# A change to a kernel

A Trainium2 kernel in Tile. Each change is traced through the code before it is run; then its result is given, and at the end why.

## The reference

~~~python
import numpy as np
def setup_inputs():
    batch, seq_len, hidden_dim = 8, 1024, 1024
    intermediate_dim = 4 * hidden_dim
    return {
        "x": np.random.randn(batch, seq_len, hidden_dim).astype(np.float32),
        "w_gate": np.random.randn(hidden_dim, intermediate_dim).astype(np.float32),
        "w_up": np.random.randn(hidden_dim, intermediate_dim).astype(np.float32),
        "w_down": np.random.randn(intermediate_dim, hidden_dim).astype(np.float32),
    }
def reference(x: np.ndarray, w_gate: np.ndarray, w_up: np.ndarray, w_down: np.ndarray) -> np.ndarray:
    gate = x @ w_gate
    up = x @ w_up
    gate = 0.5 * gate * (1 + np.tanh(np.sqrt(2 / np.pi) * (gate + 0.044715 * gate ** 3)))
    h = gate * up
    return (h @ w_down).astype(np.float32)
import numpy as _np_drawn
_drawn = setup_inputs
def setup_inputs():
    _np_drawn.random.seed(177362081)
    return _drawn()
~~~

## The kernel

This version passes the check below.

~~~python
from contextlib import ExitStack
import concourse.bass as bass
import concourse.tile as tile
from concourse import bass_utils, mybir
from concourse._compat import with_exitstack
from concourse.masks import make_identity
FP32 = mybir.dt.float32
BF16 = mybir.dt.bfloat16
@with_exitstack
def kernel_body(
    ctx: ExitStack,
    tc: tile.TileContext,
    x: bass.AP,
    w_gate: bass.AP,
    w_up: bass.AP,
    w_down: bass.AP,
    out: bass.AP,
):
    nc = tc.nc
    x2 = x.flatten_outer_dims()
    out2 = out.flatten_outer_dims()
    M, K = x2.shape
    _, I = w_gate.shape
    H = w_down.shape[1]
    P = 128
    KC = K // P
    IC = I // P
    MT = 512
    NB = 256
    HT = 512
    n_mt = M // MT
    n_nb = I // NB
    n_ns = NB // P
    n_hh = H // HT
    n_m128 = MT // P
    wg_v = w_gate.rearrange("(kc k) n -> k kc n", k=P)
    wu_v = w_up.rearrange("(kc k) n -> k kc n", k=P)
    wd_v = w_down.rearrange("(nc n) h -> n nc h", n=P)
    wg_bf = nc.dram_tensor("geglu_wg_bf", (P, KC, I), BF16, kind="Internal").ap()
    wu_bf = nc.dram_tensor("geglu_wu_bf", (P, KC, I), BF16, kind="Internal").ap()
    const_pool = ctx.enter_context(tc.tile_pool(name="const", bufs=1))
    identity = const_pool.tile([P, P], BF16)
    make_identity(nc, identity)
    wd_pool = ctx.enter_context(tc.tile_pool(name="wd", bufs=1))
    wds_pool = ctx.enter_context(tc.tile_pool(name="wdstage", bufs=1))
    xT_pool = ctx.enter_context(tc.tile_pool(name="xT", bufs=2))
    xld_pool = ctx.enter_context(tc.tile_pool(name="xld", bufs=5))
    xbf_pool = ctx.enter_context(tc.tile_pool(name="xbf", bufs=5))
    wstage_pool = ctx.enter_context(tc.tile_pool(name="wstage", bufs=2))
    wbf_pool = ctx.enter_context(tc.tile_pool(name="wbf", bufs=2))
    hT_pool = ctx.enter_context(tc.tile_pool(name="hT", bufs=1))
    tmp_pool = ctx.enter_context(tc.tile_pool(name="tmp", bufs=4))
    out_pool = ctx.enter_context(tc.tile_pool(name="outsb", bufs=4))
    psum_pool = ctx.enter_context(tc.tile_pool(name="psum", bufs=2, space=bass.MemoryType.PSUM))
    tpsum_pool = ctx.enter_context(tc.tile_pool(name="tpsum", bufs=2, space=bass.MemoryType.PSUM))
    wd_b = wd_pool.tile([P, IC, H], BF16)
    WDC = 4
    for c in range(IC // WDC):
        wd_f = wds_pool.tile([P, WDC, H], FP32, tag="wdf")
        nc.sync.dma_start(out=wd_f, in_=wd_v[:, c * WDC:(c + 1) * WDC, :])
        nc.any.tensor_copy(out=wd_b[:, c * WDC:(c + 1) * WDC, :], in_=wd_f)
    for mi in range(n_mt):
        m0 = mi * MT
        xT_sb = xT_pool.tile([P, KC, MT], BF16, tag="xT")
        xbs = []
        for mm in range(MT // P):
            x_tile = xld_pool.tile([P, K], FP32, tag="xld")
            nc.sync.dma_start(out=x_tile, in_=x2[m0 + mm * P:m0 + (mm + 1) * P, :])
            xb_tile = xbf_pool.tile([P, K], BF16, tag="xbf")
            nc.any.tensor_copy(out=xb_tile, in_=x_tile)
            xbs.append(xb_tile)
        for kc in range(KC):
            tp = tpsum_pool.tile([P, MT], BF16, tag="tps")
            for mm in range(MT // P):
                nc.tensor.transpose(
                    tp[:, mm * P:(mm + 1) * P],
                    xbs[mm][:, kc * P:(kc + 1) * P],
                    identity,
                )
            nc.any.tensor_copy(out=xT_sb[:, kc, :], in_=tp)
        hT_sb = hT_pool.tile([P, IC, MT], BF16, tag="hTsb")
        for nb in range(n_nb):
            nsl = slice(nb * NB, (nb + 1) * NB)
            if mi == 0:
                wg_f = wstage_pool.tile([P, KC, NB], FP32, tag="wsf")
                nc.sync.dma_start(out=wg_f, in_=wg_v[:, :, nsl])
                wg_b = wbf_pool.tile([P, KC, NB], BF16, tag="wgb")
                nc.any.tensor_copy(out=wg_b, in_=wg_f)
                nc.sync.dma_start(out=wg_bf[:, :, nsl], in_=wg_b)
                wu_f = wstage_pool.tile([P, KC, NB], FP32, tag="wsf")
                nc.sync.dma_start(out=wu_f, in_=wu_v[:, :, nsl])
                wu_b = wbf_pool.tile([P, KC, NB], BF16, tag="wub")
                nc.any.tensor_copy(out=wu_b, in_=wu_f)
                nc.sync.dma_start(out=wu_bf[:, :, nsl], in_=wu_b)
            else:
                wg_b = wbf_pool.tile([P, KC, NB], BF16, tag="wgb")
                nc.sync.dma_start(out=wg_b, in_=wg_bf[:, :, nsl])
                wu_b = wbf_pool.tile([P, KC, NB], BF16, tag="wub")
                nc.sync.dma_start(out=wu_b, in_=wu_bf[:, :, nsl])
            for ns in range(n_ns):
                ncidx = nb * n_ns + ns
                pg = psum_pool.tile([P, MT], FP32, tag="pg")
                pu = psum_pool.tile([P, MT], FP32, tag="pu")
                for kc in range(KC):
                    nc.tensor.matmul(
                        pg,
                        wg_b[:, kc, ns * P:(ns + 1) * P],
                        xT_sb[:, kc, :],
                        start=(kc == 0),
                        stop=(kc == KC - 1),
                    )
                for kc in range(KC):
                    nc.tensor.matmul(
                        pu,
                        wu_b[:, kc, ns * P:(ns + 1) * P],
                        xT_sb[:, kc, :],
                        start=(kc == 0),
                        stop=(kc == KC - 1),
                    )
                gl = tmp_pool.tile([P, MT], BF16, tag="gl")
                nc.scalar.activation(
                    gl, pg, mybir.ActivationFunctionType.Gelu_apprx_tanh
                )
                nc.vector.tensor_tensor(
                    hT_sb[:, ncidx, :], gl, pu, mybir.AluOpType.mult
                )
        for m128 in range(n_m128):
            for hh in range(n_hh):
                po = psum_pool.tile([P, HT], FP32, tag="po")
                for ncidx in range(IC):
                    nc.tensor.matmul(
                        po,
                        hT_sb[:, ncidx, m128 * P:(m128 + 1) * P],
                        wd_b[:, ncidx, hh * HT:(hh + 1) * HT],
                        start=(ncidx == 0),
                        stop=(ncidx == IC - 1),
                    )
                ot = out_pool.tile([P, HT], FP32, tag="ot")
                nc.any.tensor_copy(out=ot, in_=po)
                mm0 = m0 + m128 * P
                nc.sync.dma_start(
                    out=out2[mm0:mm0 + P, hh * HT:(hh + 1) * HT], in_=ot
                )
_INS = ['x', 'w_gate', 'w_up', 'w_down']
_OUTS = [((8, 1024, 1024), 'float32')]
def kernel(**inputs):
    import numpy as _np
    import concourse.bacc as _bacc
    import concourse.tile as _tile
    from concourse import mybir as _mybir
    from concourse.bass_utils import run_bass_kernel_spmd as _run
    nc = _bacc.Bacc("TRN2", target_bir_lowering=False, num_devices=1)
    arrays, args = {}, []
    for name in _INS:
        a = _np.ascontiguousarray(inputs[name])
        if a.dtype.kind in "iu":
            a = a.astype(_np.int64)
        arrays[f"in_{name}_dram"] = a
        args.append(nc.dram_tensor(f"in_{name}_dram", a.shape, _mybir.dt.from_np(a.dtype), kind="ExternalInput").ap())
    for i, (shape, dtype) in enumerate(_OUTS):
        dt = _mybir.dt.from_np(_np.dtype(dtype))
        args.append(nc.dram_tensor(f"out_{i}_dram", shape, dt, kind="ExternalOutput").ap())
    with _tile.TileContext(nc) as tc:
        kernel_body(tc, *args)
    r = _run(nc, [arrays], core_ids=[0])
    got = tuple(r.results[0][f"out_{i}_dram"] for i in range(len(_OUTS)))
    return got[0]
~~~

## The check

Each version is built for the chip and then run in the instruction-level simulator with its race detector on. The run must end, and the outputs must be finite and agree with the reference within bounds. A version can fail by a data race, a semaphore race, a deadlock, NaN or inf, wrong values, a read of memory that it has not written, or a refusal by the build. The simulator fills memory that was never written with NaN and refuses most reads of bytes that still belong to an earlier tile. Tile gives a tile its slot at its first write; tiles of one tag take their slots in the order in which the code first writes them, while other ready work may be reordered; a deadlock over slots is found when the kernel is built.

## Change 1, to the kernel above

~~~diff
--- before.py
+++ after.py
@@ -3,9 +3,15 @@
 import concourse.tile as tile
 from concourse import bass_utils, mybir
 from concourse._compat import with_exitstack
-from concourse.masks import make_identity
 FP32 = mybir.dt.float32
-BF16 = mybir.dt.bfloat16
+FP16 = mybir.dt.float16
+ADD = mybir.AluOpType.add
+SUB = mybir.AluOpType.subtract
+MUL = mybir.AluOpType.mult
+GELU = mybir.ActivationFunctionType.Gelu_apprx_tanh
+COPY = mybir.ActivationFunctionType.Copy
+HSC = 1.0 / 16.0
+OSC = 16.0
 @with_exitstack
 def kernel_body(
     ctx: ExitStack,
@@ -19,128 +25,333 @@
     nc = tc.nc
     x2 = x.flatten_outer_dims()
     out2 = out.flatten_outer_dims()
+    P = 128
     M, K = x2.shape
-    _, I = w_gate.shape
+    I = w_gate.shape[1]
     H = w_down.shape[1]
-    P = 128
-    KC = K // P
-    IC = I // P
-    MT = 512
-    NB = 256
-    HT = 512
-    n_mt = M // MT
-    n_nb = I // NB
-    n_ns = NB // P
-    n_hh = H // HT
-    n_m128 = MT // P
-    wg_v = w_gate.rearrange("(kc k) n -> k kc n", k=P)
-    wu_v = w_up.rearrange("(kc k) n -> k kc n", k=P)
+    TOK = 1024
+    MH = 512
+    HH = H // 2
+    KH = K // P // 2
+    NPASS = M // TOK
+    NP = I // P // 2
+    G = MH // P
+    WSRC = 3
+    w_v = [w.rearrange("(kc k) n -> k kc n", k=P) for w in (w_gate, w_up)]
     wd_v = w_down.rearrange("(nc n) h -> n nc h", n=P)
-    wg_bf = nc.dram_tensor("geglu_wg_bf", (P, KC, I), BF16, kind="Internal").ap()
-    wu_bf = nc.dram_tensor("geglu_wu_bf", (P, KC, I), BF16, kind="Internal").ap()
-    const_pool = ctx.enter_context(tc.tile_pool(name="const", bufs=1))
-    identity = const_pool.tile([P, P], BF16)
-    make_identity(nc, identity)
-    wd_pool = ctx.enter_context(tc.tile_pool(name="wd", bufs=1))
-    wds_pool = ctx.enter_context(tc.tile_pool(name="wdstage", bufs=1))
-    xT_pool = ctx.enter_context(tc.tile_pool(name="xT", bufs=2))
-    xld_pool = ctx.enter_context(tc.tile_pool(name="xld", bufs=5))
-    xbf_pool = ctx.enter_context(tc.tile_pool(name="xbf", bufs=5))
-    wstage_pool = ctx.enter_context(tc.tile_pool(name="wstage", bufs=2))
-    wbf_pool = ctx.enter_context(tc.tile_pool(name="wbf", bufs=2))
-    hT_pool = ctx.enter_context(tc.tile_pool(name="hT", bufs=1))
-    tmp_pool = ctx.enter_context(tc.tile_pool(name="tmp", bufs=4))
-    out_pool = ctx.enter_context(tc.tile_pool(name="outsb", bufs=4))
-    psum_pool = ctx.enter_context(tc.tile_pool(name="psum", bufs=2, space=bass.MemoryType.PSUM))
-    tpsum_pool = ctx.enter_context(tc.tile_pool(name="tpsum", bufs=2, space=bass.MemoryType.PSUM))
-    wd_b = wd_pool.tile([P, IC, H], BF16)
-    WDC = 4
-    for c in range(IC // WDC):
-        wd_f = wds_pool.tile([P, WDC, H], FP32, tag="wdf")
-        nc.sync.dma_start(out=wd_f, in_=wd_v[:, c * WDC:(c + 1) * WDC, :])
-        nc.any.tensor_copy(out=wd_b[:, c * WDC:(c + 1) * WDC, :], in_=wd_f)
-    for mi in range(n_mt):
-        m0 = mi * MT
-        xT_sb = xT_pool.tile([P, KC, MT], BF16, tag="xT")
-        xbs = []
-        for mm in range(MT // P):
-            x_tile = xld_pool.tile([P, K], FP32, tag="xld")
-            nc.sync.dma_start(out=x_tile, in_=x2[m0 + mm * P:m0 + (mm + 1) * P, :])
-            xb_tile = xbf_pool.tile([P, K], BF16, tag="xbf")
-            nc.any.tensor_copy(out=xb_tile, in_=x_tile)
-            xbs.append(xb_tile)
-        for kc in range(KC):
-            tp = tpsum_pool.tile([P, MT], BF16, tag="tps")
-            for mm in range(MT // P):
-                nc.tensor.transpose(
-                    tp[:, mm * P:(mm + 1) * P],
-                    xbs[mm][:, kc * P:(kc + 1) * P],
-                    identity,
+    xh = nc.dram_tensor("x_half", (M, K), FP16, kind="Internal").ap()
+    wop = [
+        nc.dram_tensor(f"w_ops{i}", (NP, P, 4096), FP16, kind="Internal").ap()
+        for i in range(2)
+    ]
+    wdop = nc.dram_tensor("wd_ops", (14, P, 8, HH), FP16, kind="Internal").ap()
+    const = ctx.enter_context(tc.tile_pool(name="const", bufs=1))
+    ring = ctx.enter_context(tc.tile_pool(name="ring", bufs=6))
+    tmp = ctx.enter_context(tc.tile_pool(name="tmp", bufs=14))
+    psum = ctx.enter_context(
+        tc.tile_pool(name="psum", bufs=8, space=bass.MemoryType.PSUM)
+    )
+    xq = {
+        n: const.tile([P, KH, MH], FP16, name=f"x_{n}")
+        for n in ("b11", "b12", "b21", "b22", "t1", "t2", "t3", "t4")
+    }
+    hq = {
+        n: const.tile([P, NP, MH], FP16, name=f"h_{n}")
+        for n in ("a11", "a12", "a21", "a22", "s3")
+    }
+    ctx.enter_context(tc.manual_schedule())
+    def cast_x(p):
+        r = slice(p * TOK, (p + 1) * TOK)
+        nc.gpsimd.dma_start(out=xh[r, :], in_=x2[r, :])
+    def transpose_x(p):
+        for n, kh, mh in (("b11", 0, 0), ("b21", 1, 0), ("b12", 0, 1), ("b22", 1, 1)):
+            r0 = p * TOK + mh * MH
+            nc.sync.dma_start_transpose(
+                out=xq[n], in_=xh[r0 : r0 + MH, kh * MH : (kh + 1) * MH]
+            )
+    def sums_x():
+        t = nc.vector.tensor_tensor
+        t(xq["t1"], xq["b12"], xq["b11"], SUB)
+        t(xq["t2"], xq["b22"], xq["t1"], SUB)
+        t(xq["t3"], xq["b22"], xq["b12"], SUB)
+        t(xq["t4"], xq["b21"], xq["t2"], SUB)
+    chunks = {}
+    def raw(c):
+        return c[:, 0:2048].rearrange("p (k n) -> p k n", n=2 * P)
+    def ssum(c):
+        return c[:, 2048:4096].rearrange("p (s k n) -> p s k n", s=4, k=KH)
+    def load_w(p, i):
+        if i >= NP:
+            p, i = p + 1, i - NP
+        if p >= NPASS:
+            return
+        for w in range(2):
+            c = ring.tile([P, 4096], FP16, tag="ring", name="wc")
+            chunks[p, i, w] = c
+            if from_source(p, i):
+                nc.gpsimd.dma_start(
+                    out=raw(c), in_=w_v[w][:, :, i * 2 * P : (i + 1) * 2 * P]
                 )
-            nc.any.tensor_copy(out=xT_sb[:, kc, :], in_=tp)
-        hT_sb = hT_pool.tile([P, IC, MT], BF16, tag="hTsb")
-        for nb in range(n_nb):
-            nsl = slice(nb * NB, (nb + 1) * NB)
-            if mi == 0:
-                wg_f = wstage_pool.tile([P, KC, NB], FP32, tag="wsf")
-                nc.sync.dma_start(out=wg_f, in_=wg_v[:, :, nsl])
-                wg_b = wbf_pool.tile([P, KC, NB], BF16, tag="wgb")
-                nc.any.tensor_copy(out=wg_b, in_=wg_f)
-                nc.sync.dma_start(out=wg_bf[:, :, nsl], in_=wg_b)
-                wu_f = wstage_pool.tile([P, KC, NB], FP32, tag="wsf")
-                nc.sync.dma_start(out=wu_f, in_=wu_v[:, :, nsl])
-                wu_b = wbf_pool.tile([P, KC, NB], BF16, tag="wub")
-                nc.any.tensor_copy(out=wu_b, in_=wu_f)
-                nc.sync.dma_start(out=wu_bf[:, :, nsl], in_=wu_b)
             else:
-                wg_b = wbf_pool.tile([P, KC, NB], BF16, tag="wgb")
-                nc.sync.dma_start(out=wg_b, in_=wg_bf[:, :, nsl])
-                wu_b = wbf_pool.tile([P, KC, NB], BF16, tag="wub")
-                nc.sync.dma_start(out=wu_b, in_=wu_bf[:, :, nsl])
-            for ns in range(n_ns):
-                ncidx = nb * n_ns + ns
-                pg = psum_pool.tile([P, MT], FP32, tag="pg")
-                pu = psum_pool.tile([P, MT], FP32, tag="pu")
-                for kc in range(KC):
-                    nc.tensor.matmul(
-                        pg,
-                        wg_b[:, kc, ns * P:(ns + 1) * P],
-                        xT_sb[:, kc, :],
-                        start=(kc == 0),
-                        stop=(kc == KC - 1),
-                    )
-                for kc in range(KC):
-                    nc.tensor.matmul(
-                        pu,
-                        wu_b[:, kc, ns * P:(ns + 1) * P],
-                        xT_sb[:, kc, :],
-                        start=(kc == 0),
-                        stop=(kc == KC - 1),
-                    )
-                gl = tmp_pool.tile([P, MT], BF16, tag="gl")
-                nc.scalar.activation(
-                    gl, pg, mybir.ActivationFunctionType.Gelu_apprx_tanh
+                nc.sync.dma_start(out=c, in_=wop[w][i])
+    def from_source(p, i):
+        return p < 2 or (p == 2 and i < NP // 2)
+    def keeps(p, i):
+        return (p == 1 and i >= NP // 2) or (p == 2 and i < NP // 2)
+    def sums_w(p, i, w):
+        if i >= NP:
+            p, i = p + 1, i - NP
+        if p >= NPASS or not from_source(p, i):
+            return
+        c = chunks[p, i, w]
+        r, s = raw(c), ssum(c)
+        a11, a12 = r[:, 0:KH, 0:P], r[:, KH : 2 * KH, 0:P]
+        a21, a22 = r[:, 0:KH, P : 2 * P], r[:, KH : 2 * KH, P : 2 * P]
+        t = nc.vector.tensor_tensor
+        t(s[:, 0], a21, a22, ADD)
+        t(s[:, 1], s[:, 0], a11, SUB)
+        t(s[:, 2], a11, a21, SUB)
+        t(s[:, 3], a12, s[:, 1], SUB)
+        if keeps(p, i):
+            nc.sync.dma_start(out=wop[w][i], in_=c)
+    def wd_load(q):
+        st = hq["s3"].rearrange("p a b -> p (a b)")[:, 0:4096]
+        nc.gpsimd.dma_start(
+            out=st.rearrange("p (t h) -> p t h", t=4), in_=wd_v[:, 4 * q : 4 * q + 4, :]
+        )
+    def wd_views():
+        f = hq["s3"].rearrange("p a b -> p (a b)")
+        st = f[:, 0:4096].rearrange("p (j e h) -> p j e h", j=2, e=2)
+        tt = f[:, 4096:8192].rearrange("p (v j h) -> p v j h", v=4, j=2)
+        b11, b12 = st[:, :, 0, 0:HH], st[:, :, 0, HH : 2 * HH]
+        b21, b22 = st[:, :, 1, 0:HH], st[:, :, 1, HH : 2 * HH]
+        return tt, b11, b12, b21, b22
+    def wd_sums(k):
+        tt, b11, b12, b21, b22 = wd_views()
+        t = nc.vector.tensor_tensor
+        if k == 0:
+            t(tt[:, 1], b12, b11, SUB)
+        elif k == 1:
+            t(tt[:, 0], b22, tt[:, 1], SUB)
+        elif k == 2:
+            t(tt[:, 2], b22, b12, SUB)
+        else:
+            t(tt[:, 3], b21, tt[:, 0], SUB)
+    def wd_store(q):
+        tt, b11, b12, b21, b22 = wd_views()
+        nb, o = q // 4, 2 * (q % 4)
+        def dst(v):
+            return wdop[2 * v + nb, :, o : o + 2, :]
+        for v, src in (
+            (0, b11), (1, b21), (5, b22),
+            (2, tt[:, 0]), (3, tt[:, 1]), (4, tt[:, 2]), (6, tt[:, 3]),
+        ):
+            nc.sync.dma_start(out=dst(v), in_=src)
+    dchunks = {}
+    def load_d(p, k):
+        if k >= 14:
+            return
+        c = ring.tile([P, 8, HH], FP16, tag="ring", name="dc")
+        dchunks[p, k] = c
+        nc.sync.dma_start(out=c, in_=wdop[k])
+    SEQ = [
+        ("P1", 0), ("P1", 1), ("P5", 0), ("P6", 0), ("P6", 1), ("P5", 1), ("P7", 0),
+        ("P7", 1), ("P2", 0), ("P4", 0), ("P4", 1), ("P2", 1), ("P3", 0), ("P3", 1),
+    ]
+    def w_operand(c, name):
+        r, s = raw(c), ssum(c)
+        return {
+            "P1": lambda k: r[:, k, 0:P],
+            "P2": lambda k: r[:, KH + k, 0:P],
+            "P4": lambda k: r[:, KH + k, P : 2 * P],
+            "P5": lambda k: s[:, 0, k],
+            "P6": lambda k: s[:, 1, k],
+            "P7": lambda k: s[:, 2, k],
+            "P3": lambda k: s[:, 3, k],
+        }[name]
+    X_OPERAND = {
+        "P1": "b11", "P2": "b21", "P3": "b22", "P4": "t4", "P5": "t1", "P6": "t2", "P7": "t3",
+    }
+    pending = []
+    def pair(p, i, extra):
+        bank = {}
+        t = {}
+        def tl(n):
+            t[n] = tmp.tile([P, MH], FP32, tag="tmp", name="t")
+            return t[n]
+        def product(name, w):
+            b = {"P1": "a", "P6": "a", "P7": "a", "P4": "a", "P5": "b", "P3": "b", "P2": "c"}[name]
+            first = name in ("P1", "P5", "P2")
+            if first:
+                bank[b, w] = psum.tile([P, MH], FP32, tag="ps", name=f"ps_{b}{w}")
+            ps = bank[b, w]
+            lhs = w_operand(chunks[p, i, w], name)
+            rhs = xq[X_OPERAND[name]]
+            for k in range(KH):
+                nc.tensor.matmul(
+                    ps, lhs(k), rhs[:, k, :],
+                    start=(first and k == 0), stop=(k == KH - 1),
+                    skip_group_check=True,
                 )
-                nc.vector.tensor_tensor(
-                    hT_sb[:, ncidx, :], gl, pu, mybir.AluOpType.mult
-                )
-        for m128 in range(n_m128):
-            for hh in range(n_hh):
-                po = psum_pool.tile([P, HT], FP32, tag="po")
-                for ncidx in range(IC):
-                    nc.tensor.matmul(
-                        po,
-                        hT_sb[:, ncidx, m128 * P:(m128 + 1) * P],
-                        wd_b[:, ncidx, hh * HT:(hh + 1) * HT],
-                        start=(ncidx == 0),
-                        stop=(ncidx == IC - 1),
-                    )
-                ot = out_pool.tile([P, HT], FP32, tag="ot")
-                nc.any.tensor_copy(out=ot, in_=po)
-                mm0 = m0 + m128 * P
-                nc.sync.dma_start(
-                    out=out2[mm0:mm0 + P, hh * HT:(hh + 1) * HT], in_=ot
-                )
+        def snap(n, w):
+            nc.scalar.activation(tl((n, w)), bank["a", w], COPY, scale=1.0 if w == 0 else HSC)
+        def add(n, b, w):
+            o = t[n, w]
+            if w == 0:
+                nc.vector.tensor_tensor(o, bank[b, w], o, ADD)
+            else:
+                nc.vector.scalar_tensor_tensor(o, bank[b, w], HSC, o, MUL, ADD)
+        def gelu(n):
+            nc.scalar.activation(t[n, 0], t[n, 0], GELU)
+        def prod(n, h):
+            nc.gpsimd.tensor_tensor(hq[h][:, i, :], t[n, 1], t[n, 0], MUL)
+        def h21():
+            nc.vector.scalar_tensor_tensor(
+                hq["a21"][:, i, :], bank["a", 1], HSC, t["gl21"], MUL, MUL
+            )
+        def gelu21():
+            nc.scalar.activation(tl("gl21"), bank["a", 0], GELU)
+        after = {
+            1: [lambda: snap("s1", 0)],
+            2: [lambda: snap("s1", 1)],
+            4: [lambda: snap("s2", 0)],
+            5: [lambda: snap("s2", 1)],
+            7: [lambda: snap("s3", 0)],
+            8: [lambda: snap("s3", 1), lambda: add("s3", "b", 0)],
+            9: [lambda: gelu("s3"), lambda: add("s3", "b", 1), lambda: add("s1", "c", 0)],
+            10: [gelu21, lambda: prod("s3", "a22"), lambda: gelu("s1")],
+            11: [h21],
+            12: [lambda: add("s1", "c", 1)],
+            13: [lambda: prod("s1", "a11"), lambda: add("s2", "b", 0)],
+            14: [lambda: add("s2", "b", 1)],
+        }
+        for k, (name, w) in enumerate(SEQ, 1):
+            product(name, w)
+            if k == 1:
+                for f in pending:
+                    f()
+                pending.clear()
+            for f in after.get(k, ()):
+                f()
+            for f in extra.get(k, ()):
+                f()
+        pending.extend([lambda: gelu("s2"), lambda: prod("s2", "a12")])
+    def gate_up(p):
+        for i in range(NP):
+            extra = {k: [] for k in range(1, 15)}
+            extra[1].append(lambda i=i: load_w(p, i + 2) if i + 2 < NP else None)
+            if i + 1 < NP:
+                extra[3].append(lambda i=i: sums_w(p, i + 1, 0))
+                extra[5].append(lambda i=i: sums_w(p, i + 1, 1))
+            if p == 0:
+                q, odd = divmod(i, 2)
+                if not odd:
+                    extra[2].append(lambda q=q: wd_load(q))
+                else:
+                    for k in range(4):
+                        extra[6 + k // 2].append(lambda k=k: wd_sums(k))
+                    extra[8].append(lambda q=q: wd_store(q))
+            if i == 4 and p + 1 < NPASS:
+                extra[2].append(lambda: cast_x(p + 1))
+            if i >= NP - 2:
+                extra[10].append(lambda i=i: load_d(p, 2 * (i - NP + 2)))
+                extra[12].append(lambda i=i: load_d(p, 2 * (i - NP + 2) + 1))
+            pair(p, i, extra)
+    DSEQ = ["P1", "P2", "P6", "P5", "P7", "P3", "P4"]
+    D_OPERAND = {
+        "P1": "a11", "P2": "a12", "P6": "a11", "P5": "a21", "P7": "s3", "P3": "a12", "P4": "a22",
+    }
+    def down(p):
+        bank = {}
+        t = {}
+        todo = []
+        def tl(n):
+            t[n] = tmp.tile([P, HH], FP32, tag="tmp", name="o")
+            return t[n]
+        def store(n, g, mh, hh):
+            r0 = p * TOK + mh * MH + g * P
+            nc.sync.dma_start(out=out2[r0 : r0 + P, hh * HH : (hh + 1) * HH], in_=t[n, g])
+        def snap(n, g):
+            nc.scalar.activation(tl((n, g)), bank["a", g], COPY, scale=OSC)
+        def add(n, b, g):
+            nc.vector.scalar_tensor_tensor(t[n, g], bank[b, g], OSC, t[n, g], MUL, ADD)
+        def hsum(o, a, b, op, r):
+            s = slice(4 * r, 4 * r + 4)
+            nc.vector.tensor_tensor(hq[o][:, s, :], hq[a][:, s, :], hq[b][:, s, :], op)
+        sums = {}
+        for r in range(4):
+            sums["P1", 0, r] = [("s3", "a11", "a21", SUB, r)]
+            sums["P1", 1, r] = [("a21", "a21", "a22", ADD, r)]
+            sums["P2", 0, r] = [("a11", "a21", "a11", SUB, r)]
+            sums["P6", 0, r] = [("a12", "a12", "a11", SUB, r)]
+        for v, name in enumerate(DSEQ):
+            b = {"P1": "a", "P6": "a", "P7": "a", "P4": "a", "P2": "c", "P5": "b", "P3": "b"}[name]
+            first = name in ("P1", "P2", "P5")
+            lhs = hq[D_OPERAND[name]]
+            for nb in range(2):
+                dc = dchunks[p, 2 * v + nb]
+                for g in range(G):
+                    if first and nb == 0:
+                        bank[b, g] = psum.tile([P, HH], FP32, tag="ps", name=f"ps_d{b}{g}")
+                    for n in range(8):
+                        j = 8 * nb + n
+                        nc.tensor.matmul(
+                            bank[b, g],
+                            lhs[:, j, g * P : (g + 1) * P],
+                            dc[:, n, :],
+                            start=(first and j == 0),
+                            stop=(j == NP - 1),
+                            skip_group_check=True,
+                        )
+                    if v == 0 and nb == 0 and g == 0:
+                        for f in pending:
+                            f()
+                        pending.clear()
+                    for f in todo:
+                        f()
+                    todo.clear()
+                    if nb == 1:
+                        if name in ("P1", "P6", "P7"):
+                            s = {"P1": "s1", "P6": "s2", "P7": "s3"}[name]
+                            snap(s, g)
+                            if name == "P7":
+                                add("s3", "b", g)
+                                todo.append(lambda g=g: store("s3", g, 1, 1))
+                        elif name == "P2":
+                            add("s1", "c", g)
+                            todo.append(lambda g=g: store("s1", g, 0, 0))
+                        elif name == "P3":
+                            add("s2", "b", g)
+                            todo.append(lambda g=g: store("s2", g, 0, 1))
+                        elif name == "P4":
+                            snap("o21", g)
+                            todo.append(lambda g=g: store("o21", g, 1, 0))
+                    for s in sums.get((name, nb, g), ()):
+                        hsum(*s)
+                    if nb == 0 and g == 0 and p + 1 < NPASS:
+                        if name == "P1":
+                            transpose_x(p + 1)
+                        if name == "P5":
+                            sums_x()
+                k = 2 * v + nb + 4
+                load_d(p, k)
+                if k in (14, 16):
+                    load_w(p + 1, (k - 14) // 2)
+                if k == 17 and p + 1 < NPASS:
+                    sums_w(p + 1, 0, 0)
+                    sums_w(p + 1, 0, 1)
+        for f in todo:
+            f()
+    cast_x(0)
+    load_w(0, 0)
+    load_w(0, 1)
+    transpose_x(0)
+    sums_x()
+    sums_w(0, 0, 0)
+    sums_w(0, 0, 1)
+    for p in range(NPASS):
+        gate_up(p)
+        down(p)
 _INS = ['x', 'w_gate', 'w_up', 'w_down']
 _OUTS = [((8, 1024, 1024), 'float32')]
 def kernel(**inputs):
~~~

### Trace

1. Hunks in order.
   - Constants: BF16 and `make_identity` go. FP16, ALU shorthands, `HSC` = 1/16 and `OSC` = 16 arrive.
   - Sizes: M=8192, K=1024, I=4096, H=1024, TOK=1024, MH=512, KH=4, NPASS=8, NP=16, G=4.
   - DRAM scratch: `xh`, `wop`, `wdop`. Pools: const (8 `xq`, 5 `hq`), ring 6, tmp 14, psum 8, under `manual_schedule`.
   - Loading: `cast_x`, `transpose_x`, `sums_x`, `load_w`, `sums_w`, `wd_load`/`wd_sums`/`wd_store`, `load_d`.
   - Compute: `pair` makes seven products per 256 columns of gate and up. `down` makes seven products for the output.

2. Space. `xq` 8 × 4096 B = 32768. `hq` 5 × 16384 = 81920. Ring 6 × 8192 = 49152. tmp 14 × 2048 = 28672. The sum is 192512 B, about 188 KiB, under the roughly 208 KiB usable that the Trainium skill gives. PSUM is 8 tiles of 2 KiB, exactly eight banks.

3. Ring slots. Before pair 0, chunks for i=0 and i=1 hold 4 slots. Pair i loads i+2, which takes the slots of i-1, whose matmuls were issued earlier. At i=14, `load_d` 0 and 1 take the slots of pair 13; at i=15, 2 and 3 take those of pair 14. In `down`, step m loads k=m+4 over item m-2. At m=10 two weight chunks replace d8 and d9, at m=12 they replace d10 and d11, and pair 0 of the next pass replaces d12 and d13. Every displaced tile has had its last reader issued.

4. Which version of the weights is read? `from_source` covers p=0, 1 and p=2 with i<8. `keeps` stores i≥8 at p=1 and i<8 at p=2. Reads of `wop` are p=2 with i≥8 and all of p≥3. Each read has an earlier write. `wdop` is written by all eight q (8 × 4 = 32 row blocks) in pass 0. The last `wd_store` is in pair 15 after product 8, and `load_d(0, 0)` comes in pair 14 after product 10. Does d0 (nb=0) need a later store? `nb = q // 4`, so q=0..3 fill nb=0 by pair 7. d1 is nb=1, index 1, and is loaded in pair 14 after product 12, while q=7 is stored in pair 15 after product 8.

5. That last item needs following. `wdop[1]` = v 0, nb 1 is filled by q=4..7, with o=6 for q=7. `extra[12]` at i=14 calls `load_d(0, 1)`, and q=7 has `odd` at i=15, where `extra[8]` calls `wd_store(7)`. So in pass 0 the load of `wdop[1]` is issued before its entries 6 and 7 (o=6:8) are written. `load_d` then reads DRAM bytes never written. Likewise d3 (v=1, nb=1) is loaded at i=15 after product 12, after the store at product 8, so that one is safe.6. Could the dependency tracker hold that load back? A load waits on writes recorded earlier. `wd_store(7)` is traced later, so it waits on the load instead. Ring `dc` for d1 therefore gets blocks n=6, 7 (j=14, 15) from `wdop[1]` bytes that nothing has written. The simulator fills such memory with NaN. No line reloads the chunk in pass 0.

7. Consumption: in `down(0)`, v=0 and nb=1 run `dc[:, n, :]` for n=6, 7 into `bank["a", g]` for all g. If the run gets that far, NaN enters P1, is copied by `snap("s1", g)`, and stays in bank a through P6, P7 and P4. All four output quarters of pass 0 then receive it.

8. Products in `pair`: C11=P1+P2, C12=P1+P6+P5+P3, C22=P1+P6+P7+P5, C21=P1+P6+P7+P4 with t4=b21−t2. Snapshots of bank a come after products 1/2, 4/5 and 7/8. `add("s3","b",·)` is traced at 8 and 9, before P3 at 13 and 14. The algebra holds, and each `start` bank belongs to one tile, so no bit of another group is cleared.

9. Do the h quarters fit `down`? Matmul output rows are n and columns m, so C12 is (n0, m1), put in `hq["a12"]`, and C21 is (n1, m0), put in `hq["a21"]`. `down` multiplies P2 = a12 × b21, where b21 is wd rows n1, stored to mh=0. That needs (n1, m0), but a12 holds (n0, m1). The off-diagonal quarters are exchanged, so even finite output would be wrong in every pass.

10. Other places. PSUM in `down`: a takes 4 and c takes 4. b needs slots once c is released by `add("s1","c",g)`; the slots come from a free pool, so the c banks serve. tmp has 14 for at most 7 live per pair. The transposes all issue from sync, one stream. GpSimd `prod` touches only SBUF. The casting DMAs issue from GpSimd, as the Trainium skill requires. `hsum` overwrites a11 only after P1's last matmul is traced.

11. Weighing. Two faults are certain: the early load of `wdop[1]` and the exchanged h quarters. The first is met earlier: its unwritten bytes are NaN and are read by `load_d(0, 1)` on every schedule. The second would give wrong finite values. The likely report is NaN on the way to the output, rooted in a read of unwritten DRAM.

Verdict before the run: it produces NaN or inf (chance of passing: 3 in 100).

### Result

The version produced NaN or inf.

~~~text
NonfiniteError: wd_ops has 131072 nan elements, 25%
~~~

## Trying a fix

Step 5 found it: 131072 is 128 × 2 × 512, 25% of one `wd_ops` item, the blocks 6:8 of `wdop[1]` missing from `load_d(0, 1)`. Loads must follow `wd_store(7)`. Step 9's exchanged `a12` and `a21` is mended too, as a separate fault.

~~~diff
--- before.py
+++ after.py
@@ -208,5 +208,5 @@
         def h21():
             nc.vector.scalar_tensor_tensor(
-                hq["a21"][:, i, :], bank["a", 1], HSC, t["gl21"], MUL, MUL
+                hq["a12"][:, i, :], bank["a", 1], HSC, t["gl21"], MUL, MUL
             )
         def gelu21():
@@ -236,5 +236,5 @@
             for f in extra.get(k, ()):
                 f()
-        pending.extend([lambda: gelu("s2"), lambda: prod("s2", "a12")])
+        pending.extend([lambda: gelu("s2"), lambda: prod("s2", "a21")])
     def gate_up(p):
         for i in range(NP):
@@ -254,7 +254,7 @@
             if i == 4 and p + 1 < NPASS:
                 extra[2].append(lambda: cast_x(p + 1))
-            if i >= NP - 2:
-                extra[10].append(lambda i=i: load_d(p, 2 * (i - NP + 2)))
-                extra[12].append(lambda i=i: load_d(p, 2 * (i - NP + 2) + 1))
+            if i == NP - 1:
+                for k in range(4):
+                    extra[9 + k].append(lambda k=k: load_d(p, k))
             pair(p, i, extra)
     DSEQ = ["P1", "P2", "P6", "P5", "P7", "P3", "P4"]
~~~

All four loads now follow the store after product 8 of pair 15. They take the four ring slots of pairs 13 and 14, whose readers are already issued, so no space is added. The last `prod` into `a21` still precedes the first `hsum`. What remains is the rounding of FP16 in two seven-product schemes against unprinted bounds, and any hidden ordering fault; a pass is likely. Chance of passing: 82 in 100.

The patched version passed the check.

The run confirms that both patched places together satisfy the check; neither was tested alone, and it was not run on a chip. The patch cures both faults. "Loads must follow `wd_store(7)`" is too wide: of the three moved loads, `load_d(0, 0)` and `load_d(0, 2)` read slices filled by q=3. The patch issues d0, d1 and d2 later in all passes, giving up prefetch distance. By the code only `load_d(0, 1)` had to move, behind `wd_store(7)` in pass 0; that smaller patch was not run.

## Why change 1 failed

Rule, from the check as stated and the order of the code: a load waits only for stores traced before it, and bytes of an FP16 DRAM scratch tensor (`kind="Internal"`) that no earlier store wrote are NaN in the simulator. Before the change nothing here could go wrong: `wd_b` was filled whole in SBUF before the first pass.

The second fault's rule is that of the matrix product: `down` contracts over n, so the factor of `b21` must hold the n1 rows. C21 therefore belongs in `a12`, and C12 in `a21`.

On a chip the DMA would bring whatever DRAM held into P1's matmuls, so pass 0's output would be harmed. That follows from the code; not run.

The trace in hindsight. The forecast of the trace was right. Step 5 decided it, by comparing `extra[12]` at i=14 with `extra[8]` at i=15, and step 6 named the two missing entries. The spread into all four output quarters in step 7 was not run, since the message names `wd_ops`. Step 9's exchanged quarters are a second fault by the code. The patched version swaps the two targets and passes, but no run had the late loads without the swap, so the result does not test step 9 by itself.

To carry over. When a scratch tensor is filled piecemeal and read back before the filling loop ends, place the last store into each slice and the first load of that slice on one issue timeline, and check that every piece the load reads is stored before it.
